# A change to a kernel

A Trainium2 kernel in Tile for eight cores. Each change is traced through the code before it is run; then its result is given, and at the end why.

## The inputs

From the reference program:

~~~python
D_MODEL = 1024
BATCH = 1
SEQ = 2048
DEPTH = 1
SSM_WIDTH = 512
SSM_GROUP = 16
SSM_GROUPS = SSM_WIDTH // SSM_GROUP
SSM_STATE = 64
ATT_HEADS = 8
ATT_HEAD_DIM = 64
ATT_WIDTH = ATT_HEADS * ATT_HEAD_DIM
KV_LATENT = 128
IDX_HEADS = 4
IDX_HEAD_DIM = 64
TOPK_MAX = 256
Q_BLOCK = 128
FFN_HIDDEN = ((-(-8 * D_MODEL // 3) + 255) // 256) * 256
IN_SIZES = (SSM_WIDTH, ATT_WIDTH, KV_LATENT, IDX_HEADS * IDX_HEAD_DIM, IDX_HEAD_DIM, IDX_HEADS, D_MODEL, D_MODEL)
D_IN = sum(IN_SIZES)
EPS = 1e-6
kernel_name = "hybrid_s5_dsa_swiglu_adaln"
~~~

The reference program's inputs, by name, type and shape, before any split over the cores:

~~~text
x: bfloat16 [1, 2048, 1024]
c: bfloat16 [1, 1024]
w_mod: bfloat16 [1, 1024, 6144]
b_mod: bfloat16 [1, 6144]
norm1_g: bfloat16 [1, 1024]
w_in: bfloat16 [1, 1024, 3524]
ssm_a_re: bfloat16 [1, 32, 64]
ssm_a_im: bfloat16 [1, 32, 64]
ssm_log_dt: bfloat16 [1, 32]
ssm_b_re: bfloat16 [1, 32, 64, 16]
ssm_b_im: bfloat16 [1, 32, 64, 16]
ssm_c_re: bfloat16 [1, 32, 16, 64]
ssm_c_im: bfloat16 [1, 32, 16, 64]
ssm_d: bfloat16 [1, 512]
w_ssm_glu: bfloat16 [1, 512, 2048]
b_ssm_glu: bfloat16 [1, 2048]
kv_norm_g: bfloat16 [1, 128]
idx_k_norm_g: bfloat16 [1, 64]
w_uk: bfloat16 [1, 128, 8, 64]
w_uv: bfloat16 [1, 128, 8, 64]
w_attn_proj: bfloat16 [1, 512, 1024]
w_out: bfloat16 [1, 1024, 1024]
norm2_g: bfloat16 [1, 1024]
w_ffn_gate: bfloat16 [1, 1024, 2816]
w_ffn_up: bfloat16 [1, 1024, 2816]
w_ffn_down: bfloat16 [1, 2816, 1024]
final_g: bfloat16 [1024]
~~~

## The kernel

This version passes the check below. Parts that the changes do not touch are left out, as marked.

~~~python
import math
import numpy as np
import concourse.bass as bass
from concourse import mybir
from concourse.replica_groups import PhysicalAddress, get_dma_mask_from_physical, logical_to_physical_core_id
F32 = mybir.dt.float32
BF16 = mybir.dt.bfloat16
F16 = mybir.dt.float16
ACT = mybir.ActivationFunctionType
OP = mybir.AluOpType
AX = mybir.AxisListType
CORES = ("core_a", "core_b", "hbm")
GROUPS = [list(range(8))]
EPS = 1e-6
NEG = -1.0e30
MAGIC = 12582912.0
TWO_PI = 2.0 * math.pi
D, HID, TOPK = 1024, 2816, 256
C_XS, C_Q, C_IX, C_GA = 0, 512, 1024, 1476
N_IX = 452
SPAN = 2.0 ** 13
DELTA = SPAN * 2.0 ** -31
QS = 256.0
NEG_S = -3.0 * SPAN
NIT = 16
NST = 8
NITA = 15
RING = 6
NPRE = 4
def input_shard_spec():
    return {
        "w_mod": (None, None, CORES),
        "b_mod": (None, CORES),
    }
def kernel(tc, ins, outs):
    nc = tc.nc
    out = outs[0]
    vec, act, pool, pe, sp = nc.vector, nc.scalar, nc.gpsimd, nc.tensor, nc.sync
    import contextlib
    st = contextlib.ExitStack()
    with st:
# ... lines 42 to 45 left out
        ring = st.enter_context(tc.sbuf_pool(name="ring", bufs=1))
        phase = contextlib.ExitStack()
        st.enter_context(phase)
        def newpool(name):
            phase.close()
            return phase.enter_context(tc.sbuf_pool(name=name, bufs=1, reuse_waits="tile"))
        er = newpool("er")
        ps = st.enter_context(tc.psum_pool(name="ps", bufs=4))
        pl = st.enter_context(tc.psum_pool(name="pl", bufs=2))
        def T(shape, dt, name, p=cst, **kw):
            return p.tile(list(shape), dt, name=name, **kw)
        def mmps(name="mm"):
            return ps.tile([128, 512], F32, name=name, tag="mm")
        def allgather(dst, src, stream=None):
            with tc.collective(replica_groups=GROUPS, shared_outs=[dst], sems=1, stream=stream) as cc:
                (r,) = cc.sems
                n = len(src.shape) - 1
                f = " ".join("abcd"[:n])
                inc = cc.remote_dma_broadcast_einops(dst, src, remote_sem=r, repeat=f"R p {f} -> S p R {f}")
                cc.wait_inc(r, inc, acquire=[dst])
        def alltoall(dst, src, stream=None):
            with tc.collective(replica_groups=GROUPS, shared_outs=[dst], sems=1, stream=stream) as cc:
                (r,) = cc.sems
                inc = cc.remote_dma_broadcast_einops(
                    dst, src, remote_sem=r, rearrange="R (S c) f -> S (R c) f", sizes={"S": 8, "R": 8})
                cc.wait_inc(r, inc, acquire=[dst])
        ET = mybir.EngineType
# ... lines 73 to 87 left out
        def wview(name, c0=None, c1=None):
            v = ins[name][0]
            if c0 is not None:
                v = v[:, c0:c1]
            return v.rearrange("(k p) n -> p k n", p=128)
# ... lines 93 to 109 left out
        def bcast(ap_1d, n, name):
            t = T([128, n], BF16, name)
            pool.dma_start(t[:], ap_1d.unsqueeze(0).broadcast_to([128, n]))
            return t
        gc = bcast(ins["kv_norm_g"][0], 128, "gc")
        gk = bcast(ins["idx_k_norm_g"][0], 64, "gk")
        idb = T([128, 128], BF16, "idb")
# ... lines 117 to 123 left out
        def rsqrt_pool(dst, src, w):
            pool.tensor_tensor(out=dst, in0=src, in1=mhalf[:, 0:w], op=OP.pow)
        tp = ps.tile([128, 512], BF16, name="tp", tag="mm")
# ... lines 127 to 154 left out
        for kh in range(2):
            pm = pl.tile([128, 1024], F32, name="pm", tag="pb")
# ... lines 157 to 161 left out
        tp2 = ps.tile([128, 512], BF16, name="tp2", tag="mm")
# ... lines 163 to 184 left out
        def wtile(name, shape, view, after=None):
            t = T(shape, BF16, name, ring, tag="w", bufs=RING)
            if after is not None:
                vec.tensor_copy(t[:, 0, 0:1], after)
            sp.dma_start(t[:], view)
            return t
        pidg = pool.partition_id()
        def mine(name, pat):
            v = ins[name][0].rearrange("(g s) " + pat + " -> s g " + pat, s=8)
            return v[bass.ds(pidg, 1)].rearrange("o g " + pat + " -> (o g) " + pat)
# ... lines 195 to 222 left out
        pts_ = [pl.tile([128, 1024], F32, name="pix", tag="pb") for _ in range(2)]
        trs = {}
        def xtrans(k):
            tx = mmps("tx")
            for k2 in range(2):
                for t in range(2):
                    pe.transpose(tx[:, 256 * k2 + 128 * t:256 * k2 + 128 * t + 128], xn[:, t, 128 * (k + k2):128 * (k + k2) + 128], idf[:])
                trs[k + k2] = tx[:, 256 * k2:256 * k2 + 256]
        def proj(k):
            for t in range(2):
                for i, u in enumerate((uh, ul)):
                    pe.matmul(pts_[t][:, 0:N_IX], lhsT=u[:, k, 128 * t:128 * t + 128], rhs=wix[:, k, :],
                              start=(k == 0 and i == 0), stop=(k == 7 and i == 1))
# ... lines 236 to 252 left out
        svt = ps.tile([128, 512], BF16, name="svt", tag="mm")
# ... lines 254 to 273 left out
        kth = ps.tile([128, 1024], F16, name="kth", tag="mm")
# ... lines 275 to 282 left out
        KT = T([128, 8, 256], F16, "KT", big, tag="KT")
# ... lines 284 to 286 left out
        cth = ps.tile([128, 1024], F16, name="cth", tag="mm")
# ... lines 288 to 292 left out
        cT = kv[:, :, 0:256]
        cN = kv[:, :, 256:512].rearrange("p r (t c) -> p r t c", t=2)
        xst = T([128, 4, 256], BF16, "xst", big, tag="xst")
        def xs_gen():
            for gp in range(2):
                px = mmps("px")
                for g2 in range(2):
                    g = 2 * gp + g2
                    for k in range(8):
                        pe.matmul(px[:, 256 * g2:256 * g2 + 256], lhsT=wxs[:, k, 128 * g:128 * g + 128], rhs=uh[:, k, :], start=(k == 0), stop=(k == 7))
                        if k % 2:
                            yield
                act.copy(xst[:, 2 * gp:2 * gp + 2, :].rearrange("p a b -> p (a b)"), px[:])
# ... lines 306 to 309 left out
        def q_ops(t):
# ... lines 311 to 315 left out
            def f3():
                vec.tensor_tensor(out=qlo[:], in0=qnb, in1=qh[:], op=OP.subtract)
                th = ps.tile([128, 1024], F16, name="thq", tag="mm")
                for h in range(4):
                    pe.transpose(th[:, 128 * h:128 * h + 128], qh[:, h].rearrange("p a b -> p (a b)"), idh[:])
                act.copy(qhT[:, :, 128 * t:128 * t + 128], th[:, 0:512].rearrange("p (h q) -> p h q", h=4))
                for h in range(4):
                    pe.transpose(th[:, 512 + 128 * h:640 + 128 * h], qlo[:, h].rearrange("p a b -> p (a b)"), idh[:])
                act.copy(qlT[:, :, 128 * t:128 * t + 128], th[:, 512:1024].rearrange("p (h q) -> p h q", h=4))
# ... lines 325 to 363 left out
        def low_edge():
            vec.tensor_scalar(wn[:], wrow[:], 0.0, None, op0=OP.min)
            vec.tensor_reduce(out=lo[:], in_=wn[:], axis=AX.X, op=OP.add)
            vec.tensor_scalar(lo[:], lo[:], gkm[:, 0:1], 8.02 * QS, op0=OP.mult, op1=OP.mult)
            vec.tensor_scalar(L0[:], lo[:], -(2.0 ** -10) * SPAN, None, op0=OP.add)
        md = newpool("md")
        def pt_(name, shape=(128, 4)):
            return T(list(shape), F32, name, md)
        def ptt(o, a, b, op):
            pool.tensor_tensor(out=o, in0=a, in1=b, op=op)
        def pts(o, a, s1, s2, o1, o2=None):
            if o2 is None:
                pool.tensor_scalar(o, a, s1, None, op0=o1)
            else:
                pool.tensor_scalar(o, a, s1, s2, op0=o1, op1=o2)
        are, aim = svec[:, 0:4], svec[:, 4:8]
# ... lines 380 to 399 left out
        NP = 9
# ... lines 401 to 405 left out
        def outer(o, v, w):
            ptt(o, v.unsqueeze(1).broadcast_to([128, 4, NP]), w.unsqueeze(2).broadcast_to([128, 4, NP]), OP.mult)
# ... lines 408 to 429 left out
        tiles = ((accA, 128, 1024), (accB, 256, 2048))
# ... lines 431 to 447 left out
        def tables():
            act.activation(mg[:], mg[:], ACT.Exp)
            act.activation(trg[:].rearrange("p a g n -> p (a g n)"), angf, ACT.Sin, scale=TWO_PI)
            act.activation(lb[:], lba[:], ACT.Sin, scale=TWO_PI)
# ... lines 452 to 454 left out
        def ctab(i):
            tcp = ps.tile([128, 512], BF16, name="tcp", tag="mm")
            pe.transpose(tcp[:, 0:64], crow[:, i].rearrange("p a b -> p (a b)"), idb[0:64, 0:64])
            act.copy(crt[:, i].rearrange("p g c -> p (g c)"), tcp[:, 0:64])
            act.mul(crn[:, i].rearrange("p g c -> p (g c)"), tcp[:, 0:64], -1.0)
# ... lines 460 to 470 left out
        accs = [a[:].rearrange("p r j -> p (r j)") for a in (accA, accB)]
        cst_t = lng
        jkA = T([128, 1024], BF16, "jkA", md, tag="rl", bufs=3)
        def tiny(name, w=1):
            return T([128, w], F32, name, sml, tag=name, bufs=2)
        def countA(neg_thr, name):
            c = tiny(name)
            act.activation(jkA[:], accs[0], ACT.Sign, bias=neg_thr, accum_out=c[:])
            return c
# ... lines 480 to 482 left out
        for hf in (0, 1):
# ... lines 484 to 486 left out
        for hf in range(2):
# ... lines 488 to 509 left out
        def bc16(a):
            return a.unsqueeze(2).broadcast_to([128, 4, 16])
        bbr = pt_("bbr", (128, 4, 16))
        bbi = pt_("bbi", (128, 4, 16))
# ... lines 514 to 520 left out
        WET = T([128, 4, 8, 16], BF16, "WET", md)
        WSWT = T([128, 4, 8, 16], BF16, "WSWT", md)
        WY = T([128, 4, 9, 16], BF16, "WY", md)
        WY2 = T([128, 4, 9, 16], BF16, "WY2", md)
        def pair(dst, n, terms, op):
            os_ = []
            for q, (kd, coef) in enumerate(terms):
                o = T([128, 4, 9, 16], F32, f"pr{q}", md, tag=f"pr{q}")
                ptt(o[:, :, 0:n, :], coef.unsqueeze(2).broadcast_to([128, 4, n, 16]),
                    trg[:, kd, :, 0:n].unsqueeze(3).broadcast_to([128, 4, n, 16]), OP.mult)
                os_.append(o[:, :, 0:n, :])
            ptt(dst[:], os_[0], os_[1], op)
        pair(WET, 8, ((0, bbr[:]), (1, bbi[:])), OP.subtract)
        X = T([128, 4, 256], BF16, "X", big, tag="X")
        alltoall(X[:].rearrange("p g j -> p (g j)"), xst[:].rearrange("p g j -> p (g j)"))
        pair(WSWT, 8, ((1, bbr[:]), (0, bbi[:])), OP.add)
        for hf in (0, 1):
            ptt(lng[:, hf], lng[:, hf], lnrs[hf][:], OP.subtract)
        pair(WY, 9, ((2, crt[:, 0]), (3, crt[:, 1])), OP.subtract)
        def f_cst():
            act.activation(cst_t[:], lng[:], ACT.Sin, scale=TWO_PI)
# ... lines 542 to 545 left out
        def countB(thr, name):
            c = tiny(name)
            vec.tensor_scalar(j16, y16, thr, None, op0=OP.is_ge, op1=OP.add, accum_out=c[:])
            return c
        wukT = T([128, 4, 128], BF16, "wukT", md, tag="dgd")
        qT = T([128, 4, 256], F16, "qT", md, tag="zc")
        qlat = T([128, 8, 256], F16, "qlat", big)
        qlv = qlat[:].rearrange("p (a b) j -> p a b j", b=2)
        def f_wuk():
            tw = ps.tile([128, 512], BF16, name="tw", tag="mm")
            for hp in range(4):
                pe.transpose(tw[:, 128 * hp:128 * hp + 128], wuk[:, 128 * hp:128 * hp + 128], idb[:])
            act.copy(wukT[:].rearrange("p a b -> p (a b)"), tw[:])
        def f_q(gp):
            pq = mmps("pq")
            for g2 in range(2):
                hp = 2 * gp + g2
                for k in range(8):
                    pe.matmul(pq[:, 256 * g2:256 * g2 + 256], lhsT=wq[:, k, 128 * hp:128 * hp + 128], rhs=uh[:, k, :],
                              start=(k == 0), stop=(k == 7))
            act.copy(qT[:, 2 * gp:2 * gp + 2, :].rearrange("p a b -> p (a b)"), pq[:])
        def f_ql(h2, hh):
            pa = mmps("pqa")
            for i in range(2):
                hp = 2 * hh + i
                pe.matmul(pa[:, 256 * i:256 * i + 256], lhsT=wukT[64 * h2:64 * h2 + 64, hp, :],
                          rhs=qT[64 * h2:64 * h2 + 64, hp, :], start=True, stop=True)
            act.mul(qlv[:, 2 * hh:2 * hh + 2, h2, :], pa[:].rearrange("p (a j) -> p a j", a=2), 0.125)
        sga = T([128, 8, 256], BF16, "sga", big, tag="qhl")
        sgb = T([128, 8, 256], BF16, "sgb", big)
        def f_gate(i, fp):
            dst = (sga, sgb)[i // 2]
            pg = mmps("pg")
            for f2 in range(2):
                for k in range(8):
                    c0 = 128 * (2 * fp + f2)
                    pe.matmul(pg[:, 256 * f2:256 * f2 + 256], lhsT=wg[i][:, k, c0:c0 + 128], rhs=uh[:, k, :],
                              start=(k == 0), stop=(k == 7))
            f0 = 4 * (i % 2) + 2 * fp
            act.activation(dst[:, f0:f0 + 2, :].rearrange("p a b -> p (a b)"), pg[:], ACT.Sigmoid)
        gbc = T([128, 3, D], BF16, "gbc", big)
        mrow = T([24, 128], BF16, "mrow")
        def f_row():
            tpm = ps.tile([128, 512], BF16, name="tpm", tag="mm")
            pe.transpose(tpm[0:24, 0:128], m24[:], idb[:])
            act.copy(mrow[:], tpm[0:24, 0:128])
        def f_gbc(i):
            pb_ = pl.tile([128, 1024], F32, name="pbc", tag="pb")
            for k in range(8):
                pe.matmul(pb_[:, 128 * k:128 * k + 128], lhsT=idb[0:24, 8 * i + k:8 * i + k + 1].broadcast_to([24, 128]),
                          rhs=mrow[:], start=True, stop=True)
            return pb_
        wes = {}
        def f_we(src, nm):
            dst = T([128, 4, 128], BF16, nm, md, tag="wsw" if nm == "WSW" else nm)
            wes[nm] = dst
            tt_ = ps.tile([128, 512], BF16, name="tt_", tag="mm")
            for g in range(4):
                pe.transpose(tt_[:, 128 * g:128 * g + 128], src[:, g].rearrange("p l c -> p (l c)"), idb[:])
            act.copy(dst[:].rearrange("p g m -> p (g m)"), tt_[:])
        ss = {}
        WT = T([128, 4, 128], BF16, "WT", md)
        def f_toep():
            fpad = T([128, 4, 240], BF16, "fpad", md)
            ypad = T([128, 4, 256], BF16, "ypad", md)
            ss["pads"] = (fpad, ypad)
            pair(WY2, 9, ((3, crn[:, 0]), (2, crn[:, 1])), OP.add)
            pool.memset(fpad[:], 0.0)
            pool.memset(ypad[:], 0.0)
            ss["dgd"] = dgd = T([128, 4, 128], BF16, "dgd", md, tag="dgd")
            for g in range(4):
                pts(dgd[:, g, :], idf[:], svec[:, 8 + g:9 + g], None, OP.mult)
            pool.tensor_copy(fpad[:, :, 112:128], WET[:, :, 7, :])
            pool.tensor_copy(ypad[:, :, 128:256], WY[:, :, 0:8, :].rearrange("p g l c -> p g (l c)"))
        def f_ptz():
            (fpad, ypad), dgd = ss["pads"], ss["dgd"]
            ptz = pl.tile([128, 1024], F32, name="ptz", tag="pb")
            for g in range(4):
                for l in range(8):
                    pe.matmul(ptz[:, 128 * g:128 * g + 128], lhsT=fpad[:, g, 112 - 16 * l:240 - 16 * l],
                              rhs=ypad[:, g, 128 - 16 * l:256 - 16 * l], start=(l == 0), stop=False)
                pe.matmul(ptz[:, 128 * g:128 * g + 128], lhsT=idb[:], rhs=dgd[:, g, :], start=False, stop=True)
            act.copy(WT[:].rearrange("p g m -> p (g m)"), ptz[:, 0:512])
        def f_ep(gp):
            if gp == 0:
# ... lines 631 to 634 left out
            for g2 in range(2):
                g = 2 * gp + g2
                pe.matmul(pe1[:, 256 * g2:256 * g2 + 256], lhsT=wes["WE"][:, g, :], rhs=X[:, g, :], start=True, stop=True)
                pe.matmul(pe2[:, 256 * g2:256 * g2 + 256], lhsT=wes["WSW"][:, g, :], rhs=X[:, g, :], start=True, stop=True)
            sl = slice(2 * gp, 2 * gp + 2)
            t1 = T([128, 512], F32, "t1", md, tag="rl", bufs=3)
# ... lines 641 to 644 left out
        def f_zs(gp):
            Ep, Zs = ss["Ep"], ss["Zs"]
            for g in (2 * gp, 2 * gp + 1):
                vec.tensor_tensor_scan(out=Zs[:, g, 1:256], data0=m8[:, g:g + 1].broadcast_to([128, 255]), data1=Ep[:, g, 0:255],
                                       initial=0.0, op0=OP.mult, op1=OP.add)
            if gp == 0:
                ss["zc"] = T([128, 4, 256], BF16, "zc", md, tag="zc")
                ss["zsn"] = T([128, 4, 256], BF16, "zsn", md, tag="zsn")
                pool.memset(ss["zc"][:, :, 0:1], 0.0)
                pool.memset(ss["zsn"][:, :, 0:1], 0.0)
            sl = slice(2 * gp, 2 * gp + 2)
            ptt(ss["zc"][:, sl, 1:256], Zs[:, sl, 1:256], CTt[:, sl, 0:255], OP.mult)
            ptt(ss["zsn"][:, sl, 1:256], Zs[:, sl, 1:256], STt[:, sl, 0:255], OP.mult)
        gy = T([128, 4, 256], BF16, "gy", big, tag="xst")
        def f_y(gp):
            py = mmps("py")
            for g2 in range(2):
                g = 2 * gp + g2
                o = py[:, 256 * g2:256 * g2 + 256]
                pe.matmul(o, lhsT=WT[:, g, :], rhs=X[:, g, :], start=True, stop=False)
                pe.matmul(o, lhsT=WY[:, g, 1:9, :].rearrange("p l c -> p (l c)"), rhs=ss["zc"][:, g, :], start=False, stop=False)
                pe.matmul(o, lhsT=WY2[:, g, 1:9, :].rearrange("p l c -> p (l c)"), rhs=ss["zsn"][:, g, :], start=False, stop=True)
            act.activation(gy[:, 2 * gp:2 * gp + 2, :].rearrange("p a b -> p (a b)"), py[:], ACT.Gelu_apprx_tanh)
        from functools import partial as P_
        fill = {0: [f_wuk, P_(f_q, 0)], 1: [P_(f_q, 1)], 2: [P_(f_we, WET, "WE"), P_(f_ql, 0, 0)],
                3: [P_(f_we, WSWT, "WSW"), P_(f_ql, 0, 1)], 4: [P_(f_ql, 1, 0), f_cst], 5: [P_(f_ep, 0), P_(f_ql, 1, 1)],
                6: [P_(f_ep, 1), f_toep], 7: [P_(f_gate, 0, 0)], 8: [P_(f_zs, 0), P_(f_gate, 0, 1)], 9: [P_(f_zs, 1), P_(f_gate, 1, 0)],
                10: [P_(f_gate, 1, 1)], 11: [P_(f_gate, 2, 0)], 12: [P_(f_gate, 2, 1), P_(f_gate, 3, 0)],
                13: [f_ptz, P_(f_gate, 3, 1)], 14: [P_(f_y, 0)], 15: [P_(f_y, 1), f_row]}
        tw_ = [dict(lo=L0[:, t:t + 1], cs=[]) for t in range(2)]
        nw = T([128, NIT + 1], F32, "nw", sml, bufs=1)
        ttA = tiny("ttA")
        def begin(t):
            z = tw_[t]
            z["hi"] = tiny(f"hi{t}")
            vec.tensor_scalar(z["hi"][:], z["lo"], SPAN, None, op0=OP.add)
            ms = []
            for e in range(2):
                m, n_ = tiny(f"m{t}{e}"), tiny(f"n{t}{e}")
                vec.tensor_scalar(m[:], z["cs"][e][:], cuts[t], NEG, op0=OP.is_lt, op1=OP.mult)
                vec.tensor_scalar(n_[:], z["cs"][e][:], cuts[t], -NEG, op0=OP.is_ge, op1=OP.mult)
                ms.append((m, n_))
            for e, edge in enumerate(edges):
                l2, h2 = tiny(f"l{t}{e}"), tiny(f"h{t}{e}")
                vec.tensor_scalar(l2[:], ms[e][0][:], edge, z["lo"], op0=OP.add, op1=OP.max)
                vec.tensor_scalar(h2[:], ms[e][1][:], edge, z["hi"][:, 0:1], op0=OP.add, op1=OP.min)
                z["lo"], z["hi"] = l2[:], h2
            z["wd"] = tiny(f"wd{t}")
            vec.tensor_tensor(out=z["wd"][:], in0=z["hi"][:], in1=z["lo"], op=OP.subtract)
            z["wt"] = T([128, NIT + 1], F32, f"wt{t}", sml, bufs=1)
            vec.tensor_scalar(z["wt"][:], pw2[:], z["wd"][:, 0:1], 0.5, op0=OP.mult, op1=OP.mult)
        vec.tensor_copy(y16, accs[1])
        tw_[0]["cs"] = csA
        tw_[1]["cs"] = [countB(edges[e], f"pd{e}") for e in range(2)]
# ... lines 699 to 705 left out
        def stepA():
            i = itA[0]
            itA[0] += 1
            nt = state[0][0]
            c = countA(nt[:, 0:1], "cA")
            sg_ = tiny("sgA")
            act.activation(sg_[:], c[:], ACT.Sign, bias=ncut[:, 0:1])
            state[0][2] = sg_
            if i + 1 < NITA:
                n2 = tiny("ntA")
                act.activation(n2[:], sg_[:], ACT.Identity, scale=nw[:, i + 1:i + 2], bias=nt[:, 0:1])
                state[0][0] = n2
        for i in range(NIT):
            tt, wt = state[1]
            ib = i % NST
            ix = ib if ib == NST - 1 else ib + 1
            c = countB(tt, "cB")
            dl = tiny("dlB")
# ... lines 724 to 727 left out
            if ib == NST - 1:
                th_ = tiny("thB")
                vec.tensor_scalar(th_[:], tn[:], wt[:, ib:ib + 1], None, op0=OP.add)
                if loB is None:
                    ta = tiny("taB")
                    vec.scalar_tensor_tensor(out=ta[:], in0=tn[:], scalar=-1.0, in1=th_[:], op0=OP.mult, op1=OP.max)
# ... lines 734 to 736 left out
                l2 = tiny("l2B")
                if loB is None:
                    vec.tensor_tensor(out=l2[:], in0=tn[:], in1=fz[:], op=OP.subtract)
                else:
                    vec.scalar_tensor_tensor(out=l2[:], in0=tn[:], scalar=fz[:, 0:1], in1=loB, op0=OP.subtract, op1=OP.add)
                w2 = tiny("w2B")
                vec.scalar_tensor_tensor(out=w2[:], in0=fz[:], scalar=2.0, in1=wt[:, ib:ib + 1], op0=OP.mult, op1=OP.add)
                if i + 1 < NIT:
                    wt = T([128, NIT + 1], F32, "wtB", sml, bufs=1)
                    vec.tensor_scalar(wt[:], pw2[:], w2[:, 0:1], 0.5, op0=OP.mult, op1=OP.mult)
                    loB = l2[:]
                    vec.tensor_scalar(y16, accs[1], loB, None, op0=OP.subtract)
                    state[1] = [wt[:, 0:1], wt]
                else:
                    state[1] = [l2, w2]
            if i == 0:
# ... lines 753 to 755 left out
                state[0] = [ttA, tw_[0]["wt"], None]
            elif i <= NITA - 2:
                stepA()
            for fn in fill.get(i, ()):
                fn()
        mbA = T([128, 1024], BF16, "mbA", big)
        mbB = T([128, 2048], BF16, "mbB", big)
        mbs = (mbA, mbB)
        def finish(t):
            tot = 1024 * (t + 1)
            if t == 0:
                sgh = tiny("sgh")
                vec.tensor_scalar(sgh[:], state[0][2][:], -1.0, 0.5, op0=OP.add, op1=OP.mult)
                loA = tiny("loA")
                vec.scalar_tensor_tensor(out=loA[:], in0=sgh[:], scalar=state[0][1][:, NITA - 1:NITA], in1=state[0][0][:],
                                         op0=OP.mult, op1=OP.subtract)
                state[0] = [loA, state[0][1][:, NITA - 1:NITA]]
            lo, wd_ = state[t]
            nhi = tiny(f"nhi{t}")
            vec.tensor_scalar(nhi[:], lo[:], -1.0, wd_[:, 0:1], op0=OP.mult, op1=OP.subtract)
            hi = tiny(f"hi{t}")
            vec.tensor_tensor(out=hi[:], in0=lo[:], in1=wd_[:, 0:1], op=OP.add)
            low = tiny(f"low{t}")
            vec.scalar_tensor_tensor(out=low[:], in0=wd_[:, 0:1], scalar=-0.5, in1=lo[:], op0=OP.mult, op1=OP.add)
            c = tiny(f"ch{t}", t + 1)
            for i in range(t + 1):
                act.activation(jkA[:], accs[t][:, 1024 * i:1024 * i + 1024], ACT.Sign, bias=nhi[:, 0:1], accum_out=c[:, i:i + 1])
            eng = (pool, vec)[t]
            y = wide if t == 1 else T([128, 1024], F32, "yA", big, tag="KT")
            eng.tensor_scalar(y[:], accs[t], hi[:, 0:1], NEG, op0=OP.is_ge, op1=OP.mult)
            eng.tensor_tensor(out=y[:], in0=y[:], in1=accs[t], op=OP.add)
            yield
            v9 = tiny(f"v9{t}", 9)
            vec.memset(v9[:, 8:9], NEG)
            vec.max(out=v9[:, 0:8], in_=y[:])
            yield
            rk = tiny(f"rk{t}")
            vec.tensor_scalar(rk[:], c[:, 0:1], -1.0, 2.0 * TOPK - 2.5 - tot, op0=OP.mult, op1=OP.add)
            if t == 1:
                vec.tensor_tensor(out=rk[:], in0=rk[:], in1=c[:, 1:2], op=OP.subtract)
            vec.tensor_scalar(rk[:], rk[:], 16.0, None, op0=OP.min)
            yield
            oh = tiny(f"oh{t}", 9)
            vec.tensor_scalar(oh[:], idx9[:], rk[:, 0:1], None, op0=OP.subtract)
            yield
            vec.tensor_tensor(out=oh[:], in0=oh[:], in1=oh[:], op=OP.mult)
            yield
            vec.scalar_tensor_tensor(out=oh[:], in0=oh[:], scalar=1.0, in1=v9[:], op0=OP.is_lt, op1=OP.mult)
            yield
            thr = tiny(f"thr{t}")
            vec.tensor_reduce(out=thr[:], in_=oh[:], axis=AX.X, op=OP.add)
            yield
            vec.tensor_tensor(out=thr[:], in0=thr[:], in1=low[:], op=OP.max)
            vec.tensor_scalar(mbs[t][:], accs[t], thr[:, 0:1], NEG, op0=OP.is_lt, op1=OP.mult)
        warm = tiny("warm")
        act.activation(warm[:], mhalf[:, 0:1], ACT.Exp)
        finB = finish(1)
        next(finB)
        wglu = [wtile(f"wglu{i}", [128, 2, 2048], wview("w_ssm_glu")[:, 2 * i:2 * i + 2, :]) for i in range(2)]
        wap = wtile("wap", [128, 4, 1024], wview("w_attn_proj"))
        wo = [wtile(f"wo{i}", [128, 4, 1024], wview("w_out")[:, 4 * i:4 * i + 4, :]) for i in range(2)]
        GY = T([128, 4, 256], BF16, "GY", big, tag="X")
        alltoall(GY[:].rearrange("p g j -> p (g j)"), gy[:].rearrange("p g j -> p (g j)"))
        yss = T([128, 8, 256], BF16, "yss", big)
        hb = T([128, 8], F32, "hb")
        pool.tensor_scalar(hb[:], pvec[:, 38:46], 0.5, None, op0=OP.mult)
        def glu(f):
            pv = mmps("pv")
            for half in range(2):
                for g in range(4):
                    c0 = 1024 * half + 128 * f
                    pe.matmul(pv[:, 256 * half:256 * half + 256], lhsT=wglu[g // 2][:, g % 2, c0:c0 + 128], rhs=GY[:, g, :],
                              start=(g == 0), stop=(g == 3))
            sg = T([128, 256], F32, "sg", wk, tag="w", bufs=11)
            act.activation(sg[:], pv[:, 256:512], ACT.Tanh, scale=0.5, bias=hb[:, f:f + 1])
            sv = T([128, 256], F32, "sv", wk, tag="w", bufs=11)
            act.activation(sv[:], pv[:, 0:256], ACT.Identity, bias=pvec[:, 30 + f:31 + f])
            pool.tensor_scalar(sg[:], sg[:], 0.5, 0.5, op0=OP.mult, op1=OP.add)
            pool.tensor_tensor(out=sv[:], in0=sg[:], in1=sv[:], op=OP.mult)
            pool.tensor_tensor(out=yss[:, f, :], in0=sv[:], in1=sga[:, f, :], op=OP.mult)
        stepA()
        stepA()
        for f in range(8):
            glu(f)
        while itA[0] < NITA:
            stepA()
        for _ in finB:
            pass
        finA = finish(0)
        next(finA)
        at = newpool("at")
        attT = T([128, 4, 256], BF16, "attT", big)
        heads = [(t, h) for t in (1, 0) for h in range(8)]
        hs = [{} for _ in heads]
        pairs, oTs = {}, {}
        def a_logits(n):
            t, h = heads[n]
            w = (128, 256)[t]
            rsl = 512 // w
            hs[n]["pb"] = []
            for hf in range(t + 1):
                pb = pl.tile([128, 1024], F32, name="pb", tag="pb")
                for q2 in range(2):
                    r0 = (hf * 2 + q2) * rsl
                    pe.matmul(pb[:, 512 * q2:512 * q2 + 512], lhsT=qlat[:, h, 128 * t:128 * t + 128],
                              rhs=cT[:, r0:r0 + rsl, 0:w], start=True, stop=True)
                hs[n]["pb"].append(pb)
        def a_mask(n):
            t, h = heads[n]
            ng = T([128, 2048], F32, "ng", at, tag="ng", bufs=2)
            m0 = -NEG
            for hf, pb in enumerate(hs[n]["pb"]):
                m1 = T([128, 1], F32, "m1", sml, tag="m1", bufs=6)
                vec.tensor_tensor_reduce(out=ng[:, 1024 * hf:1024 * hf + 1024], in0=pb[:], in1=mbs[t][:, 1024 * hf:1024 * hf + 1024],
                                         scale=-1.0, scalar=m0, op0=OP.add, op1=OP.min, accum_out=m1[:])
                m0 = m1[:, 0:1]
            hs[n].update(ng=ng, m=m0)
        def a_exp(n):
            t, h = heads[n]
            tot = 1024 * (t + 1)
            if n % 2 == 0:
                pairs[n // 2] = dict(Z=T([128, 2], F32, "Z", sml, tag="Z", bufs=3), PT=T([128, 16, 2, 128], F16, "PT", at, tag="PT", bufs=2))
            P = T([128, 2048], F16, "P", at, tag="P", bufs=2)
            act.activation(P[:, 0:tot], hs[n]["ng"][:, 0:tot], ACT.Exp, scale=-1.0, bias=hs[n]["m"],
                           accum_out=pairs[n // 2]["Z"][:, n % 2:n % 2 + 1])
            hs[n]["P"] = P
        def a_trans(n):
            t, h = heads[n]
            hs[n]["tr"] = []
            for k8 in range(t + 1):
                tr = ps.tile([128, 8, 128], F16, name="tr", tag="mm")
                for j in range(8):
                    pe.transpose(tr[:, j, :], hs[n]["P"][:, 1024 * k8 + 128 * j:1024 * k8 + 128 * j + 128], idh[:])
                hs[n]["tr"].append(tr)
        def a_evict(n):
            t, h = heads[n]
            for k8, tr in enumerate(hs[n]["tr"]):
                o = pairs[n // 2]["PT"][:, 8 * k8:8 * k8 + 8, n % 2, :]
                if (k8 if t == 1 else n % 2) == 0:
                    vec.tensor_copy(o, tr[:])
                else:
                    act.copy(o, tr[:])
        def a_sums(p):
            z = pairs[p]
            vec.reciprocal(z["Z"][:], z["Z"][:])
            dgz = T([128, 2, 128], F16, "dgz", sml)
            for i in range(2):
                pool.tensor_scalar(dgz[:, i, :], idh[:], z["Z"][:, i:i + 1], None, op0=OP.mult)
            z["dgz"] = dgz
        def a_bcast(p):
            z = pairs[p]
            z["pz"] = pz = mmps("pz")
            pe.matmul(pz[:, 0:256], lhsT=ones_h[:], rhs=z["dgz"][:].rearrange("p h q -> p (h q)"), start=True, stop=True)
            z["zb"] = T([128, 256], F32, "zb", at, tag="zb", bufs=2)
        def a_zcopy(p):
            z = pairs[p]
            act.copy(z["zb"][:], z["pz"][:, 0:256])
        def a_values(p):
            t = heads[2 * p][0]
            z = pairs[p]
            nkt = 8 * (t + 1)
            z["po"] = po = mmps("po")
            for kt in range(nkt):
                cw = cN[:, kt, 0, :] if t == 0 else cN[:, kt // 2, kt % 2, :]
                pe.matmul(po[:, 0:256], lhsT=cw, rhs=z["PT"][:, kt].rearrange("p h q -> p (h q)"), start=(kt == 0), stop=(kt == nkt - 1))
        def a_scale(p):
            t = heads[2 * p][0]
            z = pairs[p]
            if t not in oTs:
                oTs[t] = T([128, 8, 128], F16, "oT", at, tag="oT", bufs=2)
            zb = z["zb"]
            h0 = heads[2 * p][1]
            vec.tensor_tensor(out=oTs[t][:, h0:h0 + 2, :].rearrange("p h q -> p (h q)"), in0=z["po"][:, 0:256], in1=zb[:], op=OP.mult)
        def a_out(t):
            pu = mmps("pu")
            for h in range(8):
                pe.matmul(pu[64 * (h % 2):64 * (h % 2) + 64, 128 * (h // 2):128 * (h // 2) + 128],
                          lhsT=wuv[:, 64 * h:64 * h + 64], rhs=oTs[t][:, h, :], start=True, stop=True)
            act.copy(attT[:, :, 128 * t:128 * t + 128], pu[:].rearrange("p (a q) -> p a q", a=4))
        mg_ = T([128, 8, 256], BF16, "mrg", at)
        h = T([128, 2, D], F32, "h", big, tag="accB")
        u2s = [T([128, 4, 256], BF16, "u2a", big, tag="KT"), T([128, 4, 256], BF16, "u2b", big, tag="qhl")]
        def u2(k, c0, c1):
            return u2s[k // 4][:, k % 4, c0:c1]
        ms = {}
        def f32tmp():
            return T([128, 1024], F32, "tg", at, tag="tg")
        def m_pp(t):
            ms["pp"] = pp = pl.tile([128, 1024], F32, name="pp", tag="pb")
            for f in range(8):
                for k in range(4):
                    pe.matmul(pp[:, 128 * f:128 * f + 128], lhsT=wap[:, k, 128 * f:128 * f + 128], rhs=attT[:, k, 128 * t:128 * t + 128],
                              start=(k == 0), stop=(k == 3))
        def m_mix(t, parts, eng):
            tmp = f32tmp()
            n = 8 // parts
            for i in range(parts):
                fs = slice(n * i, n * i + n)
                ts_ = slice(128 * t, 128 * t + 128)
                v = tmp[:].rearrange("p (f q) -> p f q", f=8)[:, fs]
                vec.tensor_tensor(out=v, in0=ms["pp"][:].rearrange("p (f q) -> p f q", f=8)[:, fs], in1=sgb[:, fs, ts_], op=OP.mult)
                eng.tensor_tensor(out=mg_[:, fs, ts_], in0=v, in1=yss[:, fs, ts_], op=OP.add)
        def m_wo(t, c0, c1):
            if c0 == 0:
                ms["pw"] = pl.tile([128, 1024], F32, name="pw", tag="pb")
            for k in range(8):
                pe.matmul(ms["pw"][:, c0:c1], lhsT=mg_[:, k, 128 * t:128 * t + 128],
                          rhs=wo[k // 4][:, k % 4, c0:c1], start=(k == 0), stop=(k == 7))
        def m_res(t, c0, c1):
            if c0 == 0:
                ms["tg"] = f32tmp()
                ms["v"] = T([128, 2], F32, "r2v", sml, tag=f"r2v{t}")
            cs = slice(c0, c1)
            vec.tensor_tensor(out=ms["tg"][:, cs], in0=ms["pw"][:, cs], in1=gbc[:, 0, cs], op=OP.mult)
            vec.tensor_tensor(out=h[:, t, cs], in0=ms["tg"][:, cs], in1=x_sb[:, t, cs], op=OP.add)
        def m_sq(t, q, c0, c1):
            sqh = T([128, 768], BF16, "sqh", at, tag="sqh")
            act.activation(sqh[:, 0:c1 - c0], h[:, t, c0:c1], ACT.Square, scale=D ** -0.5, accum_out=ms["v"][:, q:q + 1])
        def m_norm(t):
            v = ms["v"]
            vec.tensor_scalar(v[:, 0:1], v[:, 0:1], v[:, 1:2], EPS, op0=OP.add, op1=OP.add)
            r = T([128, 1], F32, "r2", sml, tag=f"r2r{t}")
            rsqrt_pool(r[:], v[:, 0:1], 1)
            hn = T([128, D], BF16, "hn", at, tag="hn", bufs=2)
            vec.tensor_scalar(hn[:], h[:, t, :], r[:, 0:1], None, op0=OP.mult)
            ms["hn"] = hn
        def m_u2t(t):
            ms["tu"] = []
            for a in range(2):
                tu = ps.tile([128, 512], BF16, name="tu", tag="mm")
                for k in range(4):
                    pe.transpose(tu[:, 128 * k:128 * k + 128], ms["hn"][:, 512 * a + 128 * k:512 * a + 128 * k + 128], idb[:])
                ms["tu"].append(tu)
        def m_u2e(t):
            for k in range(8):
                o, i_ = u2(k, 128 * t, 128 * t + 128), ms["tu"][k // 4][:, 128 * (k % 4):128 * (k % 4) + 128]
                if k >= 4:
                    act.activation(o, i_, ACT.Identity, scale=a2[:, k:k + 1], bias=shift2[:, k:k + 1])
                else:
                    vec.tensor_scalar(o, i_, a2[:, k:k + 1], shift2[:, k:k + 1], op0=OP.mult, op1=OP.add)
        def gup(ch):
            w = T([128, 2, 8, 256], BF16, "wgu", ring, tag="w", bufs=RING)
            sp.dma_start(w[:, 0], wgv[:, :, 256 * ch:256 * ch + 256])
            sp.dma_start(w[:, 1], wuv_[:, :, 256 * ch:256 * ch + 256])
            return w
        wgu = []
        def gcopy(i):
            act.copy(gbc[:, i, :], ms["pbc"][:])
        def pe_late(n):
            if n in (8, 9):
                ms["pbc"] = f_gbc(n - 8)
            elif n == 10:
                m_pp(1)
            elif n in (12, 13):
                m_wo(1, 512 * (n - 12), 512 * (n - 12) + 512)
            elif n == 15:
                ms["pbc"] = f_gbc(2)
        def dve_late(n):
            if n == 11:
                m_mix(1, 1, pool)
            elif n in (13, 14):
                m_res(1, 512 * (n - 13), 512 * (n - 13) + 512)
            elif n == 16:
                m_norm(1)
        def act_late(n):
            if n in (9, 10):
                gcopy(n - 9)
            elif n in (14, 15):
                m_sq(1, n - 14, 512 * (n - 14), 512 * (n - 14) + 512)
            elif n == 16:
                gcopy(2)
        a_logits(0)
        a_mask(0)
        a_logits(1)
        for n in range(17):
            if n >= 4 and n % 2 == 0:
                a_zcopy(n // 2 - 2)
            if n < 16:
                a_exp(n)
            act_late(n)
            if 0 < n < 17:
                a_evict(n - 1)
            if n >= 4 and n % 2 == 0:
                a_scale(n // 2 - 2)
            if n >= 2 and n % 2 == 0 and n < 17:
                a_sums(n // 2 - 1)
            if n == 10:
                a_out(1)
            if n + 1 < 16:
                a_mask(n + 1)
            dve_late(n)
            if 4 <= n <= 6:
                for _ in range(n // 2):
                    next(finA, None)
            if n < 16:
                a_trans(n)
            if n + 2 < 16:
                a_logits(n + 2)
            pe_late(n)
            if n >= 2 and n % 2 == 0 and n < 17:
                a_values(n // 2 - 1)
                a_bcast(n // 2 - 1)
            if n in (9, 10, 11):
                wgu.append(gup(n - 9))
        a_zcopy(7)
        a_scale(7)
        hid1 = T([128, 2 * NPRE, 128], BF16, "hid1", big, tag="xst")
        def ffn1(i):
            pf = mmps("pf")
            for q in range(2):
                for k in range(8):
                    pe.matmul(pf[:, 128 * q:128 * q + 128], lhsT=wgu[i // 2][:, q, k, 128 * (i % 2):128 * (i % 2) + 128],
                              rhs=u2(k, 128, 256), start=(k == 0), stop=(k == 7))
            sl_ = T([128, 256], F32, "sl_", wk, tag="w", bufs=11)
            act.activation(sl_[:, 0:128], pf[:, 0:128], ACT.Silu)
            act.copy(sl_[:, 128:256], pf[:, 128:256])
            pool.tensor_tensor(out=hid1[:, i, :], in0=sl_[:, 0:128], in1=sl_[:, 128:256], op=OP.mult)
        m_u2t(1)
        a_out(0)
        m_u2e(1)
        m_pp(0)
        wgu.append(gup(3))
        m_mix(0, 2, vec)
        ffn1(0)
        ffn1(1)
        m_wo(0, 0, 512)
        m_res(0, 0, 512)
        m_wo(0, 512, 768)
        m_res(0, 512, 768)
        m_sq(0, 0, 0, 768)
        m_wo(0, 768, 1024)
        m_res(0, 768, 1024)
        m_sq(0, 1, 768, 1024)
        m_norm(0)
        ffn1(2)
# ... lines 1091 to 1101 left out
        for ch in range(11):
            wg_ = wgu[ch] if ch < NPRE else gup(ch)
            c1 = 128 if ch < NPRE else 256
            for i2 in range(2):
                pf = mmps("pf")
# ... lines 1107 to 1114 left out
        for i in range(6):
            kn_ = 4 if i < 5 else 2
            w = T([128, 4, D], BF16, "wd", ring, tag="w", bufs=RING)
            sp.dma_start(w[:, 0:kn_], wdv[:, 4 * i:4 * i + kn_, :])
            wd.append(w)
        ov = out[0].rearrange("(t j l) d -> j t l d", l=8, j=128)
        cols = [[(0, 512), (512, 1024)], [(0, 512), (512, 768), (768, 1024)]]
        osz = [512, 256]
        pds = [[], []]
        for t in range(2):
            for c0, c1 in cols[t]:
                pd = mmps("pd")
                pds[t].append(pd)
                for k in range(22):
                    pe.matmul(pd[:, 0:c1 - c0], lhsT=hid1[:, k, :] if t == 1 and k < 2 * NPRE else hid[:, k, 128 * t:128 * t + 128],
                              rhs=wd[k // 4][:, k % 4, c0:c1], start=(k == 0), stop=(k == 21))
        def tail(t, ob):
            hf = T([128, D], F32, "hf", lt, tag="hf", bufs=2)
            sqt = T([128, 768], BF16, "sqt", lt)
            v = T([128, 2], F32, "r3v", sml, tag=f"r3v{t}")
            n = len(cols[t])
            for i, (c0, c1) in enumerate(cols[t]):
                cs = slice(c0, c1)
                tmp = T([128, 512], F32, "tgl", lt, bufs=2)
                vec.tensor_tensor(out=tmp[:, 0:c1 - c0], in0=pds[t][i][:, 0:c1 - c0], in1=gbc[:, 1, cs], op=OP.mult)
                vec.tensor_tensor(out=h[:, t, cs], in0=tmp[:, 0:c1 - c0], in1=h[:, t, cs], op=OP.add)
                if i >= n - 2:
                    a = 0 if i == n - 2 else c0
                    act.activation(sqt[:, 0:c1 - a], h[:, t, a:c1], ACT.Square, scale=D ** -0.5, accum_out=v[:, i - n + 2:i - n + 3])
                (vec if i == n - 1 else pool).tensor_tensor(out=hf[:, cs], in0=h[:, t, cs], in1=gbc[:, 2, cs], op=OP.mult)
            vec.tensor_scalar(v[:, 0:1], v[:, 0:1], v[:, 1:2], EPS, op0=OP.add, op1=OP.add)
            r = T([128, 1], F32, "r3", sml, tag=f"r3r{t}")
            rsqrt_pool(r[:], v[:, 0:1], 1)
            for i, o in enumerate(ob):
                src = hf[:, osz[t] * i:osz[t] * i + osz[t]]
                if i % 2:
                    act.activation(o[:], src, ACT.Copy, scale=r[:, 0:1])
                else:
                    vec.tensor_scalar(o[:], src, r[:, 0:1], None, op0=OP.mult)
        recs = [T([128, D // osz[t], 7, osz[t]], BF16, f"rec{t}", lt) for t in range(2)]
        obs = [[T([128, osz[t]], BF16, f"ob{t}{q}", lt) for q in range(D // osz[t])] for t in range(2)]
        def phys(arm, r):
            return logical_to_physical_core_id(arm.logical - arm.logical % 8 + r, arm.node_id_4)
        with tc.collective(replica_groups=GROUPS, shared_outs=[r_[:] for r_ in recs], sems=6) as cc:
            for t in range(2):
# ... lines 1160 to 1180 left out
~~~

## The check

Each version is built for the chip and then run in the instruction-level simulator with its race detector on. The run must end, and the outputs must be finite and agree with the reference within bounds. A version can fail by a data race, a semaphore race, a deadlock, NaN or inf, wrong values, a read of memory that it has not written, or a refusal by the build. The simulator fills memory that was never written with NaN and refuses most reads of bytes that still belong to an earlier tile. Tile gives a tile its slot at its first write; tiles of one tag take their slots in the order in which the code first writes them, while other ready work may be reordered; a deadlock over slots is found when the kernel is built. The race detector takes semaphore waits and drains, with what follows from them, as order. Queue order serves between TensorE's matmuls and transposes, except in the row-tile case below; on another engine it does not order a compute instruction's write after an earlier compute instruction's read, whatever the distance. It also counts as data races, when nothing orders them, two engines on one PSUM bank and 32-partition quadrant, reads included; two matmuls from different row tiles of one tiling mode into one bank and quadrant; and two Pool instructions in which different Q7 cores both read or both write the same 16 partitions, the cores being counted from each operand's start partition. A wait on an engine's compute instruction covers its earlier compute instructions. Most reads of SBUF or PSUM bytes last written under another tensor's name are refused, padding included.

## Change 1, to the kernel above

~~~diff
--- before.py
+++ after.py
@@ -589,12 +589,9 @@
             tpm = ps.tile([128, 512], BF16, name="tpm", tag="mm")
             pe.transpose(tpm[0:24, 0:128], m24[:], idb[:])
             act.copy(mrow[:], tpm[0:24, 0:128])
-        def f_gbc(i):
-            pb_ = pl.tile([128, 1024], F32, name="pbc", tag="pb")
-            for k in range(8):
-                pe.matmul(pb_[:, 128 * k:128 * k + 128], lhsT=idb[0:24, 8 * i + k:8 * i + k + 1].broadcast_to([24, 128]),
-                          rhs=mrow[:], start=True, stop=True)
-            return pb_
+            scr = nc.dram_tensor("gate_rows", [3, D], BF16).ap()
+            sp.dma_start(scr.rearrange("i (k p) -> (i k) p", p=128), mrow[:])
+            sp.dma_start(gbc[:], scr.unsqueeze(0).broadcast_to([128, 3, D]))
         wes = {}
         def f_we(src, nm):
             dst = T([128, 4, 128], BF16, nm, md, tag="wsw" if nm == "WSW" else nm)
@@ -666,11 +663,11 @@
                 pe.matmul(o, lhsT=WY2[:, g, 1:9, :].rearrange("p l c -> p (l c)"), rhs=ss["zsn"][:, g, :], start=False, stop=True)
             act.activation(gy[:, 2 * gp:2 * gp + 2, :].rearrange("p a b -> p (a b)"), py[:], ACT.Gelu_apprx_tanh)
         from functools import partial as P_
-        fill = {0: [f_wuk, P_(f_q, 0)], 1: [P_(f_q, 1)], 2: [P_(f_we, WET, "WE"), P_(f_ql, 0, 0)],
+        fill = {0: [f_row, f_wuk, P_(f_q, 0)], 1: [P_(f_q, 1)], 2: [P_(f_we, WET, "WE"), P_(f_ql, 0, 0)],
                 3: [P_(f_we, WSWT, "WSW"), P_(f_ql, 0, 1)], 4: [P_(f_ql, 1, 0), f_cst], 5: [P_(f_ep, 0), P_(f_ql, 1, 1)],
                 6: [P_(f_ep, 1), f_toep], 7: [P_(f_gate, 0, 0)], 8: [P_(f_zs, 0), P_(f_gate, 0, 1)], 9: [P_(f_zs, 1), P_(f_gate, 1, 0)],
                 10: [P_(f_gate, 1, 1)], 11: [P_(f_gate, 2, 0)], 12: [P_(f_gate, 2, 1), P_(f_gate, 3, 0)],
-                13: [f_ptz, P_(f_gate, 3, 1)], 14: [P_(f_y, 0)], 15: [P_(f_y, 1), f_row]}
+                13: [f_ptz, P_(f_gate, 3, 1)], 14: [P_(f_y, 0)], 15: [P_(f_y, 1)]}
         tw_ = [dict(lo=L0[:, t:t + 1], cs=[]) for t in range(2)]
         nw = T([128, NIT + 1], F32, "nw", sml, bufs=1)
         ttA = tiny("ttA")
@@ -778,13 +775,19 @@
             low = tiny(f"low{t}")
             vec.scalar_tensor_tensor(out=low[:], in0=wd_[:, 0:1], scalar=-0.5, in1=lo[:], op0=OP.mult, op1=OP.add)
             c = tiny(f"ch{t}", t + 1)
-            for i in range(t + 1):
-                act.activation(jkA[:], accs[t][:, 1024 * i:1024 * i + 1024], ACT.Sign, bias=nhi[:, 0:1], accum_out=c[:, i:i + 1])
+            def counts():
+                for i in range(t + 1):
+                    act.activation(jkA[:], accs[t][:, 1024 * i:1024 * i + 1024], ACT.Sign, bias=nhi[:, 0:1], accum_out=c[:, i:i + 1])
+            if t == 1:
+                counts()
             eng = (pool, vec)[t]
             y = wide if t == 1 else T([128, 1024], F32, "yA", big, tag="KT")
             eng.tensor_scalar(y[:], accs[t], hi[:, 0:1], NEG, op0=OP.is_ge, op1=OP.mult)
             eng.tensor_tensor(out=y[:], in0=y[:], in1=accs[t], op=OP.add)
             yield
+            if t == 0:
+                counts()
+                yield
             v9 = tiny(f"v9{t}", 9)
             vec.memset(v9[:, 8:9], NEG)
             vec.max(out=v9[:, 0:8], in_=y[:])
@@ -833,33 +836,35 @@
             pool.tensor_scalar(sg[:], sg[:], 0.5, 0.5, op0=OP.mult, op1=OP.add)
             pool.tensor_tensor(out=sv[:], in0=sg[:], in1=sv[:], op=OP.mult)
             pool.tensor_tensor(out=yss[:, f, :], in0=sv[:], in1=sga[:, f, :], op=OP.mult)
+        def logits_half(n, hf):
+            t, h = heads[n]
+            w = (128, 256)[t]
+            rsl = 512 // w
+            pb = pl.tile([128, 1024], F32, name="pb", tag="pb")
+            for q2 in range(2):
+                r0 = (hf * 2 + q2) * rsl
+                pe.matmul(pb[:, 512 * q2:512 * q2 + 512], lhsT=qlat[:, h, 128 * t:128 * t + 128],
+                          rhs=cT[:, r0:r0 + rsl, 0:w], start=True, stop=True)
+            hs[n].setdefault("pb", []).append(pb)
+        heads = [(t, h) for t in (1, 0) for h in range(8)]
+        hs = [{} for _ in heads]
+        logits_half(0, 0)
+        logits_half(0, 1)
         stepA()
         stepA()
-        for f in range(8):
-            glu(f)
         while itA[0] < NITA:
             stepA()
+        for f in range(4):
+            glu(f)
         for _ in finB:
             pass
         finA = finish(0)
         next(finA)
+        for f in range(4, 8):
+            glu(f)
         at = newpool("at")
         attT = T([128, 4, 256], BF16, "attT", big)
-        heads = [(t, h) for t in (1, 0) for h in range(8)]
-        hs = [{} for _ in heads]
         pairs, oTs = {}, {}
-        def a_logits(n):
-            t, h = heads[n]
-            w = (128, 256)[t]
-            rsl = 512 // w
-            hs[n]["pb"] = []
-            for hf in range(t + 1):
-                pb = pl.tile([128, 1024], F32, name="pb", tag="pb")
-                for q2 in range(2):
-                    r0 = (hf * 2 + q2) * rsl
-                    pe.matmul(pb[:, 512 * q2:512 * q2 + 512], lhsT=qlat[:, h, 128 * t:128 * t + 128],
-                              rhs=cT[:, r0:r0 + rsl, 0:w], start=True, stop=True)
-                hs[n]["pb"].append(pb)
         def a_mask(n):
             t, h = heads[n]
             ng = T([128, 2048], F32, "ng", at, tag="ng", bufs=2)
@@ -999,66 +1004,57 @@
             sp.dma_start(w[:, 1], wuv_[:, :, 256 * ch:256 * ch + 256])
             return w
         wgu = []
-        def gcopy(i):
-            act.copy(gbc[:, i, :], ms["pbc"][:])
-        def pe_late(n):
-            if n in (8, 9):
-                ms["pbc"] = f_gbc(n - 8)
-            elif n == 10:
+        def pe_late(s):
+            if s == 12:
                 m_pp(1)
-            elif n in (12, 13):
-                m_wo(1, 512 * (n - 12), 512 * (n - 12) + 512)
-            elif n == 15:
-                ms["pbc"] = f_gbc(2)
-        def dve_late(n):
-            if n == 11:
+            elif s in (15, 16):
+                m_wo(1, 512 * (s - 15), 512 * (s - 15) + 512)
+        def dve_late(s):
+            if s == 13:
                 m_mix(1, 1, pool)
-            elif n in (13, 14):
-                m_res(1, 512 * (n - 13), 512 * (n - 13) + 512)
-            elif n == 16:
+            elif s in (16, 17):
+                m_res(1, 512 * (s - 16), 512 * (s - 16) + 512)
+            elif s == 18:
                 m_norm(1)
-        def act_late(n):
-            if n in (9, 10):
-                gcopy(n - 9)
-            elif n in (14, 15):
-                m_sq(1, n - 14, 512 * (n - 14), 512 * (n - 14) + 512)
-            elif n == 16:
-                gcopy(2)
-        a_logits(0)
-        a_mask(0)
-        a_logits(1)
-        for n in range(17):
-            if n >= 4 and n % 2 == 0:
-                a_zcopy(n // 2 - 2)
-            if n < 16:
-                a_exp(n)
-            act_late(n)
-            if 0 < n < 17:
-                a_evict(n - 1)
-            if n >= 4 and n % 2 == 0:
-                a_scale(n // 2 - 2)
-            if n >= 2 and n % 2 == 0 and n < 17:
-                a_sums(n // 2 - 1)
-            if n == 10:
+        def act_late(s):
+            if s in (16, 17):
+                m_sq(1, s - 16, 512 * (s - 16), 512 * (s - 16) + 512)
+        for s in range(20):
+            p = s // 2 - 2 if s % 2 == 0 and 4 <= s < 20 else None
+            if s == 12:
                 a_out(1)
-            if n + 1 < 16:
-                a_mask(n + 1)
-            dve_late(n)
-            if 4 <= n <= 6:
-                for _ in range(n // 2):
+            if s < 16:
+                a_mask(s)
+            if 1 <= s <= 16:
+                a_exp(s - 1)
+            if s == 1:
+                next(finA)
+            if 2 <= s <= 17:
+                a_trans(s - 2)
+            if p is not None:
+                a_bcast(p)
+            if s + 1 < 16:
+                logits_half(s + 1, 0)
+            if p is not None:
+                a_values(p)
+            if s + 1 < 8:
+                logits_half(s + 1, 1)
+            pe_late(s)
+            if p is not None:
+                a_zcopy(p)
+            if s % 2 == 1 and 5 <= s:
+                a_scale((s - 5) // 2)
+            if s % 2 == 1 and 3 <= s <= 17:
+                a_sums((s - 3) // 2)
+            if 4 <= s <= 7:
+                for _ in range((1, 2, 2, 2)[s - 4]):
                     next(finA, None)
-            if n < 16:
-                a_trans(n)
-            if n + 2 < 16:
-                a_logits(n + 2)
-            pe_late(n)
-            if n >= 2 and n % 2 == 0 and n < 17:
-                a_values(n // 2 - 1)
-                a_bcast(n // 2 - 1)
-            if n in (9, 10, 11):
-                wgu.append(gup(n - 9))
-        a_zcopy(7)
-        a_scale(7)
+            if 2 <= s <= 17:
+                a_evict(s - 2)
+            dve_late(s)
+            act_late(s)
+            if s in (9, 10, 11):
+                wgu.append(gup(s - 9))
         hid1 = T([128, 2 * NPRE, 128], BF16, "hid1", big, tag="xst")
         def ffn1(i):
             pf = mmps("pf")
~~~

### Trace

1. Hunks in order.
 - `f_gbc` goes. `f_row` now writes `mrow` to DRAM `gate_rows` and reads it back into `gbc`, by two `sp` DMAs.
 - `fill`: `f_row` moves from trip 15 to trip 0.
 - `finish`: for t=0 the Sign counts move behind an extra `yield`. They touch `jkA`, `c`, `nhi`, `accs[0]`.
 - `a_logits` becomes `logits_half`. Both halves of head 0 are issued before the last `stepA` calls, and `glu` is split 4 + 4 (tags "pb", "mm").
 - The attention loop becomes 20 trips with new offsets. `gcopy` and the `f_gbc` calls are gone.

2. Gate rows: shapes. `mrow` is [24,128]. `scr.rearrange("i (k p) -> (i k) p", p=128)` gives 3·8 = 24 rows of 128. The old matmul selected row 8i+k into columns 128k of `gbc[:, i]`, and DRAM row i holds rows 8i..8i+7 in that order, so the values match. The read is [128,3,1024] from a source with step 0 on dim 0. The Trainium skill's DMA page lets a source repeat, and both sides are BF16, so no cast is asked of an SP DMA. DRAM to SBUF is legal.

3. Gate rows: order. Does the second DMA see the first one's bytes? The DMA page states that one queue does not order a DMA's read after an earlier DMA's write; a completion wait is needed. No wait is written here, since the framework generates them. `scr` is a plain DRAM tensor and not a pool tile, so the printed lines do not show which history tracks it. This remains a risk, not a finding.

4. Is `m24` written by trip 0? Its writer is in left-out lines, so nothing is guessed. Within printed code, no trip from 0 to 14 writes `m24`, so the move crosses no printed producer. `gbc` has its own tag in `big`. Its readers, `m_res` and `tail`, come later, and all three rows are filled by the one DMA, so removing `gcopy(2)` loses nothing.

5. Generator trips for `finA`. The first `next` forms `y`. The one at s=1 runs `counts()` and yields. Seven segments remain: max, rk, subtract, square, stt, reduce, mask. The counts (1,2,2,2) for s=4..7 sum to 7. `mbA` is therefore complete in code at s=7, before `a_mask(8)` at s=8, the first with t=0. `c` is read in the rk segment at s=5, after s=1. This matches.

6. Where does `counts()` write at s=1? `jkA = T([128, 1024], BF16, "jkA", md, tag="rl", bufs=3)` lies in `md`, and `at = newpool("at")` runs `phase.close()` before s=1. Formerly the t=0 counts ran in the `next(finA)` before that call. Now an ACT write of 2 KiB per partition is traced to a tile of a closed pool, while `ng`, `P` and `PT` come from the pool that reuses the space. This is the most serious suspicion.

7. Followed further: `reuse_waits="tile"` makes new tiles wait for old ones, and a tile's release depends on all its accessors. If the late accessor counts, an overlapping `at` tile waits for `counts()`. `counts()` needs `nhi` and `accs[0]`, both ready before the loop, and nothing from `at`. On ACT it stands in code after `a_exp(0)`, which needs `ng`. A strict ACT order would then give a cycle, but ready work may be reordered, so the count can be placed first and there is no data cycle. If the closed pool instead records only accessors traced before the close, the write is unordered against `at` tiles wherever they overlap. Neither the overlap nor that rule is printed. `jkA`'s contents are never read, so only its write could do harm.

8. Other operands of the late `finA` segments: `low`, `rk`, `oh`, `v9` use `tiny`, hence `sml`; `yA` and `mbA` are in `big`. The passing version already ran these later segments inside the loop. Only `jkA` is newly late.

9. "pb" slots, two of them. `logits_half(0,0)` and `(0,1)` take both. Between them and s=0, `stepA`, `glu` and `finB` use no `pl`. At s=0 `a_mask(0)` reads both, then head 1's two halves follow. At s=6 head 7 gets both halves. At s=7 head 8 gets hf=0 only, since 8<8 is false, and t=0 needs one. At s=12 `a_mask(12)` precedes `logits_half(13,0)` and `pp`. At s=13 `a_mask(13)` frees one for head 14, then `m_mix` frees `pp`. At s=15 `pw` is taken after `a_mask(15)`, and `m_res` drains it at s=16 and 17. No slot is asked for before its release in code.

10. "mm" slots, four. At s=4: `a_trans(2)` writes two `tr`, then `pz`, then `po`: four. `a_zcopy(0)` and `a_evict(2)` follow and free three. At s=5 `a_trans(3)` takes two while `po` waits for `a_scale(0)` in that trip. At s=6 four are free again. At s=12 `pu` is copied out by ACT before one `tr`, `pz` and `po`: even together these are four. This fits.

11. Pair order. Exp(2p) is at s=2p+1 and exp(2p+1) at 2p+2. Evict(2p+1) and `a_sums(p)` are at 2p+3, bcast, values and zcopy at 2p+4, scale at 2p+5. For p=0 that is 1,2,3,4,5; for p=7 it is 15,16,17,18,19, and `range(20)` includes 19.
 - `PT` (2 bufs): pair p is first written at 2p+2, after pair p-2 was read at 2p.
 - `P` (2): exp(n+2) at n+3 follows trans(n) at n+2.
 - `ng` (2): mask(n+2) at n+2 follows exp(n) at n+1.
 - `m1` (6): at most four are alive.
 - `Z` (3): two are alive. `dgz` (2) is next written at 2p+5, after bcast at 2p+4.
 
12. Merge. `a_out(1)` at s=12 needs scales 0..3, made at s=5,7,9,11. `a_out(0)` after the loop needs scales 4..7, at s=13..19. `m_wo(1)` at s=15 and 16 follows `m_mix` at 13; `m_res` at 16 and 17 is followed by `m_sq` in the same trip and `m_norm` at 18, before `m_u2t(1)`. The second `m_wo` half is a different bank of `pw` from the first half being read.

13. Ring. `gup` at s=9..11 keeps the old numbers. `wglu` is last read by `glu(7)`, before the loop. `gup(3)` still follows `m_pp(0)`, the last reader of `wap`. No new wait arises.

14. Early logits: `qlat` is filled by the last `f_ql` in trip 5 and `cT` lies in `kv`; both precede `logits_half(0,0)`. `heads` and `hs` are defined before use, and `setdefault` makes the list in order 0, 1.

15. Weighing. No finding is certain on every schedule. The riskiest access is the late ACT write of `jkA` after `md` is closed; what may close it is `reuse_waits="tile"` together with the write's lack of any `at` operand. Next is the DRAM round trip of `gate_rows`. If either dependency is not carried, a data race would come first. The forecast leans to a pass, with considerable doubt.

Verdict before the run: it passes the check (chance of passing: 45 in 100).

### Result

The version deadlocked.

~~~text
concourse.bass_interp.DeadlockException: Deadlock detected!
Tile pb_1653 (needed by I-1654, InstMatmult from kernel.py::846) is waiting for a slot of tag 'pb' (without tag= or offset=, a tile's tag is its name) of pool 'pl' (bufs=2); all of that tag's slots are held by pb_1466, pb_1469.
Tile wgu_2408 (needed by I-2409, InstDMACopy from kernel.py::1003) is waiting for a slot of tag 'w' of pool 'ring' (bufs=6); all of that tag's slots are held by wap_1452, wgu_2031, wgu_2073, wgu_2101, wo0_1454, wo1_1456.
If the tiles on a line above must be live at the same time, raise bufs= for their tag or give some of them another tag.
Core 0, ins I-1639, BassTilePoolBoundary (release boundary of pool md) from kernel.py::50 deadlocked waiting for instruction I-1668, InstActivation from kernel.py::780 to complete in instruction I-1639
Core 0, ins I-1639, BassTilePoolBoundary (release boundary of pool md) from kernel.py::50 deadlocked waiting for instruction I-5429, BassTileRelease from test.py::544 to start in instruction I-1639
Core 0, ins I-1640, BassTilePoolBoundary (alloc boundary of pool at) from kernel.py::51 deadlocked waiting for instruction I-1639, BassTilePoolBoundary (release boundary of pool md) from kernel.py::50 to start in instruction I-1640
Core 0, ins I-1650, InstCustomDveAnt from kernel.py::874 deadlocked waiting for instruction I-1640, BassTilePoolBoundary (alloc boundary of pool at) from kernel.py::51 to complete in instruction I-1650
Core 0, ins I-1652, InstCustomDveAnt from kernel.py::874 deadlocked waiting for instruction I-1650, InstCustomDveAnt from kernel.py::874 to complete in instruction I-1652
Core 0, ins I-1652, InstCustomDveAnt from kernel.py::874 deadlocked waiting for instruction I-1640, BassTilePoolBoundary (alloc boundary of pool at) from kernel.py::51 to complete in instruction I-1652
Core 0, ins I-1655, InstMatmult from kernel.py::846 deadlocked waiting for instruction I-1654, InstMatmult from kernel.py::846 to start in instruction I-1655
[cut]
~~~

## Trying a fix

Step 6 named the late write. `I-1668` (line 780) is the Sign count into `jkA`, traced after `newpool("at")`; `md`'s boundary `I-1639` awaits it, and `I-1640` and the first mask `I-1650` follow. The count stands behind `a_exp(0)`. It needs scratch outside `md`: `mbA`, still empty, costs no space.

~~~diff
--- before.py
+++ after.py
@@ -778,5 +778,5 @@
             def counts():
                 for i in range(t + 1):
-                    act.activation(jkA[:], accs[t][:, 1024 * i:1024 * i + 1024], ACT.Sign, bias=nhi[:, 0:1], accum_out=c[:, i:i + 1])
+                    act.activation((mbA, jkA)[t][:], accs[t][:, 1024 * i:1024 * i + 1024], ACT.Sign, bias=nhi[:, 0:1], accum_out=c[:, i:i + 1])
             if t == 1:
                 counts()
~~~

With the patch the t=0 count touches no printed `md` tile, so the boundary need not wait for it; the `pb` and `wgu` slot lines were its consequences. `mbA` is [128, 1024] BF16 in `big`, with its own tag, and the final mask overwrites all of it before `a_mask(8)` reads it. No tile is added. The `gate_rows` round trip and unseen tile uses remain the main risk, but a pass is the likelier outcome. Chance of passing: 74 in 100.

The patched version passed the check.

The patched version passed the simulator's check; it was not run on a chip. The patch cures the fault: the late t=0 count leaves `md` and keeps its place at s=1. It gives up no order: the final mask's write of `mbA` already followed the count through `c`, `rk`, `oh` and `thr`. A scratch tile in `at` should also do if the pool has room. The pass fits the reading that the `pb` and `wgu` lines were consequences; no hunk was tested alone.

## Why change 1 failed

The deciding rule comes from the message: a closed pool's release boundary waits for users of its tiles traced after the close, and the alloc boundary of the next pool on its bytes waits for that release. Code order held the cycle's remaining edge, from the count to the first mask; the printed message stops before it, so this edge is likely rather than shown. The kernel before the change ran these counts in the first `next(finA)`, before `newpool("at")`.

On a chip. The build stops while the instructions are being ordered, so no program exists and nothing reaches a chip.

The trace in hindsight. Step 7 stated the cycle: "A strict ACT order would then give a cycle, but ready work may be reordered, so the count can be placed first and there is no data cycle." That freedom was assumed, but this kernel does not give it: a `tc.manual_schedule` over all five engines, in left-out lines, holds ACT to its written order. The order of `a_exp(s - 1)` before `if s == 1: next(finA)`, the `md` argument of `jkA` and `phase.close()` were all printed and, with ACT held to its written order, give the deadlock.

Step 15 named only a data race as the alternative and dropped that cycle. It also took `reuse_waits="tile"` for part of what may close the risk, but the wait of `at` for `md` is one half of the cycle. Steps 9 and 13 counted slots on the premise that `a_mask(0)` runs.

The `gate_rows` DMA pair of step 3 stays unchanged in the patched version, so the simulator's check reports no race there. The recounts in steps 5, 10 and 11 hold.

To carry over. When a generator's instructions are moved across a pool switch, check the pool of every tile each later segment touches, scratch outputs included. If such a late user of the closed pool is written behind an instruction that needs the new pool, treat it as a deadlock risk and do not rely on reordering to clear it.
